# Mixer-output norms: squaring the last output chunk directly from its PSUM bank, with matching changes on the tensor, scalar and vector engines

A Trainium2 kernel in raw Bass, reviewed for correctness before it was run.

## The reference

~~~python
import math
import jax, jax.numpy as jnp
from jax import lax
import numpy as np
D_MODEL = 1024
BATCH = 1
SEQ = 512
DEPTH = 1
N_HEADS = 8
HEAD_DIM = 64
ATT_WIDTH = N_HEADS * HEAD_DIM
PATTERNS = ((128, 1), (512, 4), (2048, 16))
SSM_GROUPS = 16
SSM_GROUP_CH = 16
SSM_WIDTH = SSM_GROUPS * SSM_GROUP_CH
SSM_STATE = 64
D_FF = 2048
CONV_W = 3
IN_WIDTH = 3 * ATT_WIDTH + SSM_WIDTH + 2 * D_MODEL
EPS = 1e-6
NEG_INF = -1e30
def _rmsnorm(x, g):
    x32 = x.astype(jnp.float32)
    y = x32 * lax.rsqrt(jnp.mean(x32 * x32, axis=-1, keepdims=True) + EPS)
    return y.astype(x.dtype) * g
def _modulate(x, g, shift, scale):
    return _rmsnorm(x, g) * (1 + scale[:, None, :]) + shift[:, None, :]
def _alibi_slopes():
    return np.array([2.0 ** (-8.0 * (h + 1) / N_HEADS) for h in range(N_HEADS)], dtype=np.float32)
def _dilated_window_attention(q, k, v, slopes, window, dilation):
    b, s, h, hd = q.shape
    w = window // dilation
    L = s // dilation
    nb = -(-L // w)
    Lp = nb * w
    X = b * dilation
    def to_sub(t):
        t = t.reshape(b, L, dilation, h, hd).transpose(0, 2, 3, 1, 4)
        return t.reshape(X, h, L, hd)
    qs, ks, vs = to_sub(q), to_sub(k), to_sub(v)
    qb = jnp.pad(qs, ((0, 0), (0, 0), (0, Lp - L), (0, 0))).reshape(X, h, nb, w, hd)
    kp = jnp.pad(ks, ((0, 0), (0, 0), (w, Lp - L), (0, 0)))
    vp = jnp.pad(vs, ((0, 0), (0, 0), (w, Lp - L), (0, 0)))
    kb = jnp.concatenate([kp[:, :, :Lp].reshape(X, h, nb, w, hd),
                          kp[:, :, w:].reshape(X, h, nb, w, hd)], axis=3)
    vb = jnp.concatenate([vp[:, :, :Lp].reshape(X, h, nb, w, hd),
                          vp[:, :, w:].reshape(X, h, nb, w, hd)], axis=3)
    a_idx = np.arange(w)[:, None]
    j_idx = np.arange(2 * w)[None, :]
    dist = (w + a_idx - j_idx).astype(np.float32)
    kpos = np.arange(nb)[:, None, None] * w - w + j_idx[None]
    valid = (dist[None] >= 0) & (dist[None] <= w) & (kpos >= 0)
    bias = -(slopes[:, None, None] * dilation) * dist[None]
    scale = HEAD_DIM ** -0.5
    sc = jnp.einsum('xhnqd,xhnkd->xhnqk', qb, kb).astype(jnp.float32) * scale
    sc = jnp.where(valid, sc + bias[:, None], NEG_INF)
    m = jnp.max(sc, axis=-1, keepdims=True)
    p = jnp.exp(sc - m)
    den = jnp.sum(p, axis=-1, keepdims=True)
    o = jnp.einsum('xhnqk,xhnkd->xhnqd', p, vb.astype(jnp.float32)) / den
    lse = (m + jnp.log(den))[..., 0]
    o = o.reshape(X, h, Lp, hd)[:, :, :L].reshape(b, dilation, h, L, hd)
    o = o.transpose(0, 3, 1, 2, 4).reshape(b, s, h, hd)
    lse = lse.reshape(X, h, Lp)[:, :, :L].reshape(b, dilation, h, L)
    lse = lse.transpose(0, 3, 1, 2).reshape(b, s, h)
    return o, lse
def _s5_branch(u, a_re, a_im, log_dt, b_re, b_im, c_re, c_im, d_skip, w_glu, b_glu):
    f32 = jnp.float32
    bsz, s, _ = u.shape
    lr, li = a_re.astype(f32), a_im.astype(f32)
    dt = jnp.exp(log_dt.astype(f32))[:, None]
    mag = jnp.exp(lr * dt)
    ang = li * dt
    ab_re, ab_im = mag * jnp.cos(ang), mag * jnp.sin(ang)
    nr, ni = ab_re - 1.0, ab_im
    den = lr * lr + li * li
    f_re = (nr * lr + ni * li) / den
    f_im = (ni * lr - nr * li) / den
    br, bi = b_re.astype(f32), b_im.astype(f32)
    bb_re = f_re[..., None] * br - f_im[..., None] * bi
    bb_im = f_re[..., None] * bi + f_im[..., None] * br
    ug = u.astype(f32).reshape(bsz, s, SSM_GROUPS, SSM_GROUP_CH)
    bu_re = jnp.einsum('bsgc,gnc->bsgn', ug, bb_re)
    bu_im = jnp.einsum('bsgc,gnc->bsgn', ug, bb_im)
    a_re_t = jnp.broadcast_to(ab_re, bu_re.shape)
    a_im_t = jnp.broadcast_to(ab_im, bu_re.shape)
    def combine(left, right):
        ar1, ai1, xr1, xi1 = left
        ar2, ai2, xr2, xi2 = right
        return (ar2 * ar1 - ai2 * ai1,
                ar2 * ai1 + ai2 * ar1,
                ar2 * xr1 - ai2 * xi1 + xr2,
                ar2 * xi1 + ai2 * xr1 + xi2)
    _, _, xr, xi = lax.associative_scan(combine, (a_re_t, a_im_t, bu_re, bu_im), axis=1)
    y = (jnp.einsum('bsgn,gcn->bsgc', xr, c_re.astype(f32))
         - jnp.einsum('bsgn,gcn->bsgc', xi, c_im.astype(f32))
         + d_skip.astype(f32).reshape(SSM_GROUPS, SSM_GROUP_CH) * ug)
    y = y.reshape(bsz, s, SSM_WIDTH).astype(u.dtype)
    y = jax.nn.gelu(y)
    return y * jax.nn.sigmoid(y @ w_glu + b_glu)
def _hybrid_mixer(u, w_in, b_gate, a_re, a_im, log_dt, b_re, b_im, c_re, c_im,
                  d_skip, w_glu, b_glu, w_proj_att, w_proj_ssm, w_out):
    bsz, s, _ = u.shape
    proj = u @ w_in
    q, k, v, us, g_att, g_ssm = jnp.split(
        proj, [ATT_WIDTH, 2 * ATT_WIDTH, 3 * ATT_WIDTH, 3 * ATT_WIDTH + SSM_WIDTH,
               3 * ATT_WIDTH + SSM_WIDTH + D_MODEL], axis=-1)
    q = q.reshape(bsz, s, N_HEADS, HEAD_DIM)
    k = k.reshape(bsz, s, N_HEADS, HEAD_DIM)
    v = v.reshape(bsz, s, N_HEADS, HEAD_DIM)
    slopes = _alibi_slopes()
    outs, lses = [], []
    for window, dilation in PATTERNS:
        o, lse = _dilated_window_attention(q, k, v, slopes, window, dilation)
        outs.append(o)
        lses.append(lse)
    wts = jax.nn.softmax(jnp.stack(lses, axis=0), axis=0)
    o_att = jnp.sum(wts[..., None] * jnp.stack(outs, axis=0), axis=0)
    o_att = o_att.reshape(bsz, s, ATT_WIDTH).astype(u.dtype)
    y_att = o_att @ w_proj_att
    y_ssm = _s5_branch(us, a_re, a_im, log_dt, b_re, b_im, c_re, c_im,
                       d_skip, w_glu, b_glu) @ w_proj_ssm
    gb_att, gb_ssm = jnp.split(b_gate, 2, axis=-1)
    merged = jax.nn.sigmoid(g_att + gb_att) * y_att + jax.nn.sigmoid(g_ssm + gb_ssm) * y_ssm
    return merged @ w_out
def _conv_ffn(u, w_up, w_conv, b_conv, w_down):
    s = u.shape[1]
    a, val = jnp.split(u @ w_up, 2, axis=-1)
    ap = jnp.pad(a, ((0, 0), (CONV_W - 1, 0), (0, 0)))
    conv = b_conv
    for j in range(CONV_W):
        conv = conv + w_conv[j] * ap[:, CONV_W - 1 - j:CONV_W - 1 - j + s]
    return (jax.nn.silu(conv) * val) @ w_down
def first_inputs(seed: int = 0) -> dict:
    key = jax.random.key(seed)
    ks = jax.random.split(key, 32)
    f32 = jnp.float32
    L, D, G, N, C = DEPTH, D_MODEL, SSM_GROUPS, SSM_STATE, SSM_GROUP_CH
    nrm = lambda k, shape, sc: jax.random.normal(k, shape, f32) * sc
    inp = {}
    inp["x"] = nrm(ks[0], (BATCH, SEQ, D), 1.0)
    inp["c"] = nrm(ks[1], (BATCH, D), 1.0)
    inp["w_ada"] = nrm(ks[2], (L, D, 6 * D), 0.5 * D ** -0.5)
    inp["b_ada"] = nrm(ks[3], (L, 6 * D), 0.02)
    inp["g_mix"] = 1.0 + nrm(ks[4], (L, D), 0.02)
    inp["w_in"] = nrm(ks[5], (L, D, IN_WIDTH), D ** -0.5)
    inp["b_gate"] = nrm(ks[6], (L, 2 * D), 0.02)
    inp["a_re"] = -0.5 + nrm(ks[7], (L, G, N), 0.01)
    inp["a_im"] = jnp.pi * jnp.arange(N, dtype=f32)[None, None, :] + nrm(ks[8], (L, G, N), 0.01)
    inp["log_dt"] = jax.random.uniform(ks[9], (L, G), f32, math.log(1e-3), math.log(1e-1))
    inp["b_re"] = nrm(ks[10], (L, G, N, C), (2 * C) ** -0.5)
    inp["b_im"] = nrm(ks[11], (L, G, N, C), (2 * C) ** -0.5)
    inp["c_re"] = nrm(ks[12], (L, G, C, N), (2 * N) ** -0.5)
    inp["c_im"] = nrm(ks[13], (L, G, C, N), (2 * N) ** -0.5)
    inp["d_skip"] = nrm(ks[14], (L, SSM_WIDTH), 1.0)
    inp["w_glu"] = nrm(ks[15], (L, SSM_WIDTH, SSM_WIDTH), SSM_WIDTH ** -0.5)
    inp["b_glu"] = nrm(ks[16], (L, SSM_WIDTH), 0.02)
    inp["w_proj_att"] = nrm(ks[17], (L, ATT_WIDTH, D), ATT_WIDTH ** -0.5)
    inp["w_proj_ssm"] = nrm(ks[18], (L, SSM_WIDTH, D), SSM_WIDTH ** -0.5)
    inp["w_out"] = nrm(ks[19], (L, D, D), D ** -0.5)
    inp["g_ffn"] = 1.0 + nrm(ks[20], (L, D), 0.02)
    inp["w_up"] = nrm(ks[21], (L, D, 2 * D_FF), D ** -0.5)
    inp["w_conv"] = nrm(ks[22], (L, CONV_W, D_FF), CONV_W ** -0.5)
    inp["b_conv"] = nrm(ks[23], (L, D_FF), 0.02)
    inp["w_down"] = nrm(ks[24], (L, D_FF, D), D_FF ** -0.5)
    inp["g_final"] = 1.0 + nrm(ks[25], (D,), 0.02)
    return inp
def first_block(x, c, w_ada, b_ada, g_mix, w_in, b_gate, a_re, a_im, log_dt, b_re, b_im,
              c_re, c_im, d_skip, w_glu, b_glu, w_proj_att, w_proj_ssm, w_out,
              g_ffn, w_up, w_conv, b_conv, w_down, g_final):
    h = x
    c_act = jax.nn.silu(c)
    for l in range(DEPTH):
        mod = c_act @ w_ada[l] + b_ada[l]
        sh1, sc1, gt1, sh2, sc2, gt2 = jnp.split(mod, 6, axis=-1)
        u = _modulate(h, g_mix[l], sh1, sc1)
        h = h + gt1[:, None, :] * _hybrid_mixer(
            u, w_in[l], b_gate[l], a_re[l], a_im[l], log_dt[l], b_re[l], b_im[l],
            c_re[l], c_im[l], d_skip[l], w_glu[l], b_glu[l],
            w_proj_att[l], w_proj_ssm[l], w_out[l])
        u = _modulate(h, g_ffn[l], sh2, sc2)
        h = h + gt2[:, None, :] * _conv_ffn(u, w_up[l], w_conv[l], b_conv[l], w_down[l])
    return _rmsnorm(h, g_final)
DEPTH_2 = 2
MIX_WIDTH = D_MODEL
ATTN_HEADS = 8
ATTN_HEAD_DIM = 64
ATTN_DIM = ATTN_HEADS * ATTN_HEAD_DIM
CONV_DIM = D_MODEL // 4
CONV_WIDTH = 3
POOL_WINDOWS = (2, 4, 8, 16)
N_POOL_GROUPS = len(POOL_WINDOWS)
POOL_DIM = D_MODEL // 4
POOL_GD = POOL_DIM // N_POOL_GROUPS
D_FF_2 = 2816
Q_BLOCK = 128
RMS_EPS = 1e-6
SPLIT_SIZES = (ATTN_DIM, ATTN_DIM, ATTN_DIM, CONV_DIM, CONV_DIM, CONV_DIM, POOL_DIM)
IN_PROJ_WIDTH = sum(SPLIT_SIZES)
SPLIT_POINTS = tuple(int(v) for v in np.cumsum(SPLIT_SIZES)[:-1])
def _rmsnorm_2(x, g):
    x32 = x.astype(jnp.float32)
    y = x32 * lax.rsqrt(jnp.mean(x32 * x32, axis=-1, keepdims=True) + RMS_EPS)
    return (y * g.astype(jnp.float32)).astype(x.dtype)
def _swiglu(h, w_gate, w_up, w_down):
    return (jax.nn.silu(h @ w_gate) * (h @ w_up)) @ w_down
def _stick_breaking_attention(q, k, v):
    B, S, H, dh = q.shape
    nb = S // Q_BLOCK
    scale = 1.0 / math.sqrt(dh)
    kh = k.transpose(0, 2, 1, 3)
    vh = v.transpose(0, 2, 1, 3)
    q_blocks = q.transpose(0, 2, 1, 3).reshape(B, H, nb, Q_BLOCK, dh).transpose(2, 0, 1, 3, 4)
    k_pos = jnp.arange(S)
    def block(args):
        q_blk, start = args
        q_pos = start + jnp.arange(Q_BLOCK)
        z = jnp.einsum('bhqd,bhkd->bhqk', q_blk, kh).astype(jnp.float32) * scale
        mask = k_pos[None, :] < q_pos[:, None]
        log_keep = jnp.where(mask, jax.nn.log_sigmoid(-z), 0.0)
        between = lax.cumsum(log_keep, axis=3, reverse=True) - log_keep
        a = jnp.where(mask, jnp.exp(jax.nn.log_sigmoid(z) + between), 0.0)
        return jnp.einsum('bhqk,bhkd->bhqd', a.astype(vh.dtype), vh)
    out = lax.map(block, (q_blocks, jnp.arange(nb) * Q_BLOCK))
    return out.transpose(1, 0, 3, 2, 4).reshape(B, S, H * dh)
def _short_conv(gate_b, gate_c, h, conv_w):
    S = h.shape[1]
    u = gate_c * h
    u_pad = jnp.pad(u, ((0, 0), (CONV_WIDTH - 1, 0), (0, 0)))
    y = conv_w[0] * u_pad[:, 0:S] + conv_w[1] * u_pad[:, 1:S + 1] + conv_w[2] * u_pad[:, 2:S + 2]
    return gate_b * y
def _multiscale_pool(p, pool_w, pool_scale):
    B, S, C = p.shape
    p32 = p.astype(jnp.float32).reshape(B, S, N_POOL_GROUPS, POOL_GD)
    cs0 = jnp.pad(jnp.cumsum(p32, axis=1), ((0, 0), (1, 0), (0, 0), (0, 0)))
    count_base = jnp.arange(1, S + 1, dtype=jnp.float32)
    outs = []
    for gi, w in enumerate(POOL_WINDOWS):
        lagged = jnp.pad(cs0[:, :S + 1 - w, gi], ((0, 0), (w - 1, 0), (0, 0)))
        mean = (cs0[:, 1:, gi] - lagged) / jnp.minimum(count_base, w)[None, :, None]
        outs.append(mean - p32[:, :, gi])
    d = jnp.stack(outs, axis=2).astype(p.dtype)
    y = jnp.einsum('bsgc,gcd->bsgd', d, pool_w).reshape(B, S, C)
    return y * pool_scale
def _mixer(h, w_in, conv_w, pool_w, pool_scale, w_out):
    B, S, _ = h.shape
    proj = h @ w_in
    q, k, v, gate_b, gate_c, conv_h, pool_in = jnp.split(proj, SPLIT_POINTS, axis=-1)
    q = q.reshape(B, S, ATTN_HEADS, ATTN_HEAD_DIM)
    k = k.reshape(B, S, ATTN_HEADS, ATTN_HEAD_DIM)
    v = v.reshape(B, S, ATTN_HEADS, ATTN_HEAD_DIM)
    attn = _stick_breaking_attention(q, k, v)
    conv = _short_conv(gate_b, gate_c, conv_h, conv_w)
    pool = _multiscale_pool(pool_in, pool_w, pool_scale)
    return jnp.concatenate([attn, conv, pool], axis=-1) @ w_out
def second_inputs(seed: int = 0) -> dict:
    key = jax.random.key(seed)
    ks = jax.random.split(key, 11)
    f32 = jnp.float32
    x = jax.random.normal(ks[0], (BATCH, SEQ, D_MODEL), f32)
    norm_g = 1.0 + 0.05 * jax.random.normal(ks[1], (DEPTH_2, 6, D_MODEL), f32)
    ffn_w_gate = jax.random.normal(ks[2], (DEPTH_2, 2, D_MODEL, D_FF_2), f32) * D_MODEL ** -0.5
    ffn_w_up = jax.random.normal(ks[3], (DEPTH_2, 2, D_MODEL, D_FF_2), f32) * D_MODEL ** -0.5
    ffn_w_down = jax.random.normal(ks[4], (DEPTH_2, 2, D_FF_2, D_MODEL), f32) * D_FF_2 ** -0.5
    w_in = jax.random.normal(ks[5], (DEPTH_2, D_MODEL, IN_PROJ_WIDTH), f32) * D_MODEL ** -0.5
    conv_w = jax.random.normal(ks[6], (DEPTH_2, CONV_WIDTH, CONV_DIM), f32) * CONV_WIDTH ** -0.5
    pool_w = jax.random.normal(ks[7], (DEPTH_2, N_POOL_GROUPS, POOL_GD, POOL_GD), f32) * POOL_GD ** -0.5
    pool_scale = 1.0 + 0.05 * jax.random.normal(ks[8], (DEPTH_2, POOL_DIM), f32)
    w_out = jax.random.normal(ks[9], (DEPTH_2, MIX_WIDTH, D_MODEL), f32) * MIX_WIDTH ** -0.5
    return {"x": x, "norm_g": norm_g, "ffn_w_gate": ffn_w_gate, "ffn_w_up": ffn_w_up,
            "ffn_w_down": ffn_w_down, "w_in": w_in, "conv_w": conv_w, "pool_w": pool_w,
            "pool_scale": pool_scale, "w_out": w_out}
def second_block(x, norm_g, ffn_w_gate, ffn_w_up, ffn_w_down, w_in, conv_w, pool_w, pool_scale, w_out):
    for l in range(DEPTH_2):
        g = norm_g[l]
        f = _swiglu(_rmsnorm_2(x, g[0]), ffn_w_gate[l, 0], ffn_w_up[l, 0], ffn_w_down[l, 0])
        x = x + 0.5 * _rmsnorm_2(f, g[1])
        m = _mixer(_rmsnorm_2(x, g[2]), w_in[l], conv_w[l], pool_w[l], pool_scale[l], w_out[l])
        x = x + _rmsnorm_2(m, g[3])
        f = _swiglu(_rmsnorm_2(x, g[4]), ffn_w_gate[l, 1], ffn_w_up[l, 1], ffn_w_down[l, 1])
        x = x + 0.5 * _rmsnorm_2(f, g[5])
    return x
def setup_inputs(seed=0):
    out = dict(first_inputs(seed))
    for name, value in second_inputs(seed + 1).items():
        if name != "x":
            out[name + "_2"] = value
    return out
def reference(
    x, c, w_ada, b_ada, g_mix, w_in, b_gate, a_re, a_im, log_dt, b_re, b_im, c_re, c_im, d_skip,
    w_glu, b_glu, w_proj_att, w_proj_ssm, w_out, g_ffn, w_up, w_conv, b_conv, w_down, g_final,
    norm_g_2, ffn_w_gate_2, ffn_w_up_2, ffn_w_down_2, w_in_2, conv_w_2, pool_w_2, pool_scale_2,
    w_out_2,
):
    x = first_block(
        x, c, w_ada, b_ada, g_mix, w_in, b_gate, a_re, a_im, log_dt, b_re, b_im, c_re, c_im,
        d_skip, w_glu, b_glu, w_proj_att, w_proj_ssm, w_out, g_ffn, w_up, w_conv, b_conv,
        w_down, g_final,
    )
    return second_block(
        x, norm_g_2, ffn_w_gate_2, ffn_w_up_2, ffn_w_down_2, w_in_2, conv_w_2, pool_w_2,
        pool_scale_2, w_out_2,
    )
_drawn_inputs = setup_inputs
def setup_inputs(seed=0):
    import zlib
    import numpy as np
    out = dict(_drawn_inputs(seed))
    spreads = {}
    factors = {'g_mix': 8.0,
     'b_gate': 8.0,
     'a_re': 64.0,
     'a_im': 60.408,
     'log_dt': 64.0,
     'b_re': 64.0,
     'b_im': 64.0,
     'c_re': 64.0,
     'c_im': 64.0,
     'b_glu': 8.0,
     'g_ffn': 6.137,
     'b_conv': 8.0}
    for name, (base, spread) in spreads.items():
        noise = np.random.default_rng([zlib.crc32(name.encode()), seed]).standard_normal(out[name].shape)
        drawn = base * np.exp(spread * noise) if base else spread * noise
        out[name] = __import__('jax').numpy.asarray(drawn.astype(out[name].dtype))
    for name, factor in factors.items():
        out[name] = (out[name] * factor).astype(out[name].dtype)
    return out
~~~

## The kernel before

This version passed the check below.

Parts that the change does not touch are left out, as marked.

~~~python
from collections import namedtuple
from contextlib import ExitStack
import concourse.bass as bass
from concourse import mybir
F32 = mybir.dt.float32
F32R = mybir.dt.float32r
ALU = mybir.AluOpType
ACT = mybir.ActivationFunctionType
P = 128
T = 512
D = 1024
DC = D // P
EPS = 1e-6
HEADS, HD = 8, 64
HEAD_PAIRS = HEADS // 2
TB = T // P
ATT_SCALE = HD ** -0.5
LAYERS = 2
SSM_TILES = 8
SSM_CH = 16
STRIDE = 4
CHUNKS = T // STRIDE
HALF1 = 8
HALF2 = 11
RING = HALF2 * P
# ... lines 26 to 29 left out
FIRST_OF_NORM = 1
# ... lines 31 to 34 left out
PAIRS_PER_LAYER = 2 * FFN2_PAIRS + MIX2_PAIRS
COLS = {}
# ... lines 37 to 44 left out
N_COLS = _at
TABS = {}
# ... lines 47 to 51 left out
N_TABS = _at
MASKS = TABS["dist"][0]
CONV_STEPS = 2
WIDEST_FIRST = (3, 2, 1, 0)
POOL_SUMS, PE_SUMS = (0, 3, 5), (1, 2, 4, 6)
NORMS = 3 * LAYERS + 1
TWO_PI_1, TWO_PI_2, TWO_PI_3 = 6.28125, 0.0019350051879882812, 3.0199159819567e-07
INV_TWO_PI = 0.15915494309189535
ROUND_MAGIC = 12582912.0
PI_SAFE, HALF_PI = 3.1415925, 1.5707963267948966
# ... lines 62 to 73 left out
def program(nc, d):
    ctx = ExitStack()
    with ctx:
        def sb(name, shape, dt=F32):
            return ctx.enter_context(nc.sbuf_tensor(name, shape, dt))
        def sem(name):
            return ctx.enter_context(nc.semaphore(name))
# ... lines 81 to 116 left out
        sq, x_acc, ux = slots(0, 2), slot(2), slots(4, 2)
        f_sq, gf_sq, f_acc, cross, cross_acc, gf_acc = (slot(n) for n in range(6))
        root_f, inv_f, inv_u, scaled, gf_total, cross_total, grown = (
            slot(11)[:, 128 + 4 * n:132 + 4 * n] for n in range(7))
# ... lines 121 to 149 left out
        y_chunk = in_h("y_chunk", 21, [SSM_TILES, CHUNKS])
        ada_late = in_h("ada_late", 17, [2 * D])
        ada_in_u = nc.alloc_sbuf_tensor_at("ada_in_u", [P, DC, D], F32, offset=u_at)
        third_hi = nc.alloc_sbuf_tensor_at("third_hi", [P, D], F32R, offset=f_at)
        third_lo = nc.alloc_sbuf_tensor_at("third_lo", [P, D], F32R, offset=f_at + D * 4)
        third_raw = nc.alloc_sbuf_tensor_at("third_raw", [P, D], F32, offset=f_at + 2 * D * 4)
        f_all = f.rearrange("p c t -> p (c t)")
        states = f_all[:, 0:4 * T].rearrange("p (r i k) -> p r i k", r=2, i=SSM_TILES)
        us_chunk = f_all[:, 4 * T:6 * T].rearrange("p (i k) -> p i k", i=SSM_TILES)
        within = f_all[:, 6 * T:8 * T].rearrange("p (i n) -> p i n", i=SSM_TILES)
        B_turn = slot(12, 4).rearrange("p (r i n) -> p r i n", r=2, i=SSM_TILES)
        B_grown = slot(8, 4).rearrange("p (r i m c) -> p r i m c", r=2, i=SSM_TILES, m=STRIDE)
        b_bar = slot(25)[:, 0:2 * SSM_TILES * SSM_CH].rearrange("p (r i c) -> p r i c", r=2, i=SSM_TILES)
        ada_in_f = f.rearrange("p (n c) t -> p n (c t)", c=4)
        ada_first = [[ada_in_u[:, k, :] for k in range(DC)],
                     [ada_in_h[:, k, :] for k in range(6)] + [slot(16, 2), slot(18, 2)]]
        ada_gate = f.rearrange("p (n c) t -> p n (c t)", c=2)
        ada_shift = [ada_late[:], ada_in_f[:, 0, :], ada_in_f[:, 1, :]]
        ada_row = [slot(20)[:, 0:2 * P], slot(20)[:, 2 * P:4 * P], slot(22)]
        gate_sum, shift_sum, gate2_sum = slot(20, 2), slot(18, 4), slot(24, 2)
        x_sq = slots(0, 8)
        banks = [ctx.enter_context(nc.psum_tensor(n, [P, T], F32)) for n in
                 ("unit_bank0", "unit_bank1", "stat_bank", "score0", "score1", "mix0", "mix1", "out_bank")]
        unit_bank, stat_bank, score, mix, out_bank = banks[0:2], banks[2], banks[3:5], banks[5:7], banks[7]
        square_sum, gf_sum, cross_sum = out_bank[:, 0:TB], mix[0][:, 0:TB], mix[0][:, TB:2 * TB]
        root_u = mix[0][:, 3 * TB:4 * TB]
        f_run, gf_run, cross_run = score[0][:], score[1][:], mix[0][:]
        first_f_run, first_gf_run = mix[0][:], mix[1][:]
        z_bank = banks[3:7]
        halves = (slice(0, T // 2), slice(T // 2, T))
        half_bank, half_rows = (unit_bank[1], unit_bank[0]), (stat_bank, mix[0])
        sum_bank = (mix[1], *score, unit_bank[0])
        root_last = out_bank[:, TB:2 * TB]
        carry = stat_bank
        x_ux = mix
        group_bank = (*unit_bank, score[1])
        consts_loaded = sem("consts_loaded")
        x_loaded = sem("x_loaded")
        cols_loaded, masks_loaded = sem("cols_loaded"), sem("masks_loaded")
        ada_loaded = [sem(f"ada_loaded{i}") for i in range(DC)]
        second_loaded = [sem(f"second_loaded{i}") for i in range(DC)]
        third_loaded = sem("third_loaded")
        x0_sums, x0_root, x0_inverse, x0_spread = (
            sem(n) for n in ("x0_sums", "x0_root", "x0_inverse", "x0_spread"))
        zeroed = sem("zeroed")
        raw_loaded = [sem(f"raw_loaded{i}") for i in range(2)]
        first_loaded = [sem(f"first_loaded{i}") for i in range(2)]
        first_hi_ready, first_lo_ready = sem("first_hi_ready"), sem("first_lo_ready")
        half_done, half_taken, half_squared = (sem(n) for n in ("half_done", "half_taken", "half_squared"))
        half_summed, half_root, half_inverse, half_spread = (
            sem(n) for n in ("half_summed", "half_root", "half_inverse", "half_spread"))
        t_ready, x_joined, x_copied = sem("t_ready"), sem("x_joined"), sem("x_copied")
        first_done, first_taken = sem("first_done"), sem("first_taken")
        u_full, u_last, totals_ready = sem("u_full"), sem("u_last"), sem("totals_ready")
        x1_sums, x1_root, x1_inverse, x1_spread = (
            sem(n) for n in ("x1_sums", "x1_root", "x1_inverse", "x1_spread"))
        sums_ready, cross_ready, cross_sums, grown_ready, root_ready, inverse_ready, spread_ready, rstd_ready = (
            sem(n) for n in ("sums_ready", "cross_ready", "cross_sums", "grown_ready", "root_ready",
                             "inverse_ready", "spread_ready", "rstd_ready"))
        hi_ready = sem("hi_ready")
        lo_ready = sem("lo_ready")
        unit_done = sem("unit_done")
        taken = [sem(f"taken{i}") for i in range(2)]
        cact_ready = sem("cact_ready")
# ... lines 214 to 220 left out
        sq_used = sem("sq_used")
        fsq_ready = sem("fsq_ready")
        fsq_added = sem("fsq_added")
        ux_ready = sem("ux_ready")
# ... lines 225 to 283 left out
        CONSTS = 16
        LAST_PAIR = LAYER0 + LAYERS * PAIRS_PER_LAYER
# ... lines 286 to 536 left out
        def _(e):
            def unit(p, s, hi, lo, ks, bank=None, first=0, before=None, signal=True, free=1, begin=True, end=True):
# ... lines 539 to 551 left out
                if signal is True or signal == "last":
                    mm.then_inc(unit_done, 1)
            def from_u(k):
                return u_hi[:, k, :]
# ... lines 556 to 561 left out
            EIGHT = range(DC)
# ... lines 563 to 571 left out
            def group_rest(s, c, last=False):
                mm = e.matmul(group_bank[s][:], group_weights(s)[0][:, c * P:(c + 1) * P], u_lo[:, c, :], start=False,
                              stop=last)
                if last:
                    mm.then_inc(unit_done, 1)
            def group_low(s, c, last=False):
                mm = e.matmul(group_bank[s][:], group_weights(s)[1][:, c * P:(c + 1) * P], u_hi[:, c, :], start=False,
                              stop=last)
                if last:
                    mm.then_inc(unit_done, 1)
            def keep_warm(n, bank=mix[1]):
                for _ in range(n):
                    e.matmul(bank[:, 0:P], tab("ident"), tab("ident"), start=True, stop=True)
# ... lines 585 to 600 left out
            def first_units(q, inserts={}):
# ... lines 602 to 612 left out
                for c in EIGHT:
                    e.wait_ge(uhi_ready, DC * (1 + q) + c + 1)
                    for w in (first_hi, first_lo):
                        for s in range(2):
                            e.matmul(score[s][:], w[:, s, c * P:(c + 1) * P], u_hi[:, c, :],
                                     start=c == 0 and w is first_hi, stop=False)
                    if c:
                        low(c - 1)
# ... lines 621 to 623 left out
            def last_unit(r, p, n_k):
# ... lines 625 to 639 left out
                def sums(hf, src, first):
                    for b in (2 * hf, 2 * hf + 1):
                        mm = e.matmul(square_sum[:, b:b + 1], src[:, b * P:(b + 1) * P], tab("ones", 0, 1),
                                      start=first and b == 2 * hf, stop=not first and b == 2 * hf + 1)
                    return mm
                def sums_of_rest(hf):
                    e.wait_ge(fsq_added, (DC - 1) * (r + 1))
                    sums(hf, f_acc, True)
                def sums_of_last(hf):
                    e.wait_ge(half_squared, hf + 1)
                    sums(hf, gf_sq, False).then_inc(half_summed, 1)
                def first_sums():
                    sums_of_rest(0)
                    sums_of_last(0)
                def half_factor(hf):
                    e.wait_ge(half_inverse, hf + 1)
                    for b in (2 * hf, 2 * hf + 1):
                        mm = e.matmul(half_rows[hf][:, b * P:(b + 1) * P], inv_f[:, b:b + 1].broadcast_to([P, P]),
                                      tab("ident"), start=True, stop=True)
                    mm.then_inc(half_spread, 1)
                def add_x(n):
                    e.matmul(sum_bank[n][:, halves[1]], tab("ident"), x[:, PE_SUMS[n], halves[1]], start=True, stop=False)
                half_products(0, {})
                half_products(1, {3: first_sums, 8: lambda: half_factor(0)})
                sums_of_rest(1)
                for n in range(3):
                    add_x(n)
                sums_of_last(1)
                half_factor(1)
                add_x(3)
                for n, c in enumerate(PE_SUMS):
                    e.wait_ge(t_ready, n + 1)
                    e.matmul(sum_bank[n][:, halves[1]], tab("ident"), f[:, c, halves[1]], start=False,
                             stop=True).then_inc(x_joined, 1)
            def first_norm():
                def sums():
                    e.wait_ge(cross_ready, 1)
                    token_sums(square_sum, f_acc).then_inc(sums_ready, 1)
                    token_sums(gf_sum, gf_acc).then_inc(cross_sums, 1)
                first_units(FIRST_OF_NORM, {3: sums, 4: lambda: spread(1, inv_f, stat_bank),
                                            6: lambda: spread(2, inv_u, mix[1])})
            def norm(r):
                e.wait_ge(fsq_added, (DC - 1) * (r + 1))
                token_sums(square_sum, f_acc, last=False)
                keep_warm(3)
                e.wait_ge(fsq_ready, 2 * DC * r + 2 * (DC - 1) + 1)
                token_sums(square_sum, f_sq, first=False).then_inc(sums_ready, 1)
                keep_warm(3)
                spread(2 * r + 1, inv_f, stat_bank)
                e.wait_ge(cross_ready, r + 1)
                mm = token_sums(gf_sum, gf_acc)
                if r:
                    mm = token_sums(cross_sum, cross_acc)
                mm.then_inc(cross_sums, 1)
                keep_warm(4)
                first_units(FIRST_OF_NORM + r, {6: lambda: spread(2 * r + 2, inv_u, mix[1])})
            def h_chunk(h0):
                return lambda c: e.wait_ge(h_ready, h0 + c + 1)
            def down(p0, h0, n_k, pairs=DC // 2):
                with e.Fori(0, pairs) as i:
                    unit(p0 + i, 0, from_h, from_h_lo, range(n_k), before=h_chunk(h0))
                    unit(p0 + i, 1, from_h, from_h_lo, range(n_k))
            def turn_v(free, free_at, src_sem, src_at, done):
                e.wait_ge(free, free_at)
                e.wait_ge(src_sem, src_at)
                for i in range(TB):
                    mm = e.transpose(out_bank[:, i * P:(i + 1) * P], vT_st[:, i * P:(i + 1) * P], tab("ident"))
                mm.then_inc(done, 1)
            def mixer2(l):
                pm = mix2(l)
                def values(j):
                    J = HEAD_PAIRS * l + j
                    e.wait_ge(v2_ready, J + 1)
                    e.wait_ge(a_ready, 8 * J + 2 * TB)
                    for i in range(TB):
# ... lines 715 to 719 left out
                def head_pair(j):
                    J = HEAD_PAIRS * l + j
# ... lines 722 to 1022 left out
        def _(e):
            def settled():
                e.wait_ge(cols_loaded, 16)
                e.wait_ge(consts_loaded, CONSTS)
            def refill(p, s, n=D):
                if not isinstance(p, int) or p > 0:
                    e.wait_ge(unit_done, 2 * p + s - 1)
                loads = p + 1 if s or (isinstance(p, int) and p == 0) else p
                e.wait_ge(raw_loaded[s], 16 * loads)
                e.activation(w_hi[:, s, 0:n], raw[:, s, 0:n], ACT.Copy).then_inc(hi_ready, 1)
            def square(q, c):
                if c >= 2:
                    e.wait_ge(sq_used, DC * q + c - 1)
                e.activation(sq[:, c % 2, :], x[:, c, :], ACT.Square).then_inc(sq_ready, 1)
            def token_root(out, src):
                e.activation(out, src, ACT.Sqrt, bias=eps[:], scale=1.0 / D).then_inc(root_ready, 1)
            def f_squares(p, s, part, c, g):
                e.wait_ge(taken[s], p + 2)
                settled()
                fc = part[:, bass.ds(c, 1), :].rearrange("p a t -> p (a t)")
                e.activation(f_sq, fc, ACT.Square).then_inc(fsq_ready, 1)
                if g is not None:
                    e.activation(gf_sq, fc, ACT.Square, scale=g(c)).then_inc(fsq_ready, 1)
            def first_high(q, s):
                e.wait_ge(first_loaded[s], 16 * (q + 1))
                e.activation(first_hi[:, s, :], first_raw[:, s, :], ACT.Copy).then_inc(first_hi_ready, 1)
            def norm(r, p, part, g):
                ahead = r < NORMS - 1
                g = g if ahead else None
                def pair(i):
                    for s in range(2):
                        refill(p + i + 1, s, D if r in (2, 5) or r == 0 else RING)
                        f_squares(p + i, s, part, 2 * i + s, g)
                with e.Fori(0, DC // 2 - 2) as i:
                    pair(i)
                if ahead:
                    first_high(FIRST_OF_NORM + r, 0)
                pair(DC // 2 - 2)
                p = p + DC // 2 - 1
                if ahead:
                    first_high(FIRST_OF_NORM + r, 1)
                    refill(p + 1, 0)
                f_squares(p, 0, part, DC - 2, g)
                if not ahead:
                    for hf, cs in enumerate(halves):
                        e.wait_ge(half_taken, hf + 1)
                        e.activation(gf_sq[:, cs], part[:, DC - 1, cs], ACT.Square).then_inc(half_squared, 1)
                        at = slice(2 * hf, 2 * hf + 2)
                        e.wait_ge(half_summed, hf + 1)
                        e.activation(root_last[:, at], square_sum[:, at], ACT.Sqrt, bias=eps[:],
                                     scale=1.0 / D).then_inc(half_root, 1)
                    def store(n):
                        c = PE_SUMS[n]
                        e.wait_ge(x_copied, n + 1)
                        e.dma_start(d["out"][c][:, halves[1]], x[:, c, halves[1]]).then_inc(out_stored, 16)
                    for n, c in enumerate(PE_SUMS):
                        e.wait_ge(x_joined, n + 1)
                        e.activation(x[:, c, halves[1]], sum_bank[n][:, halves[1]], ACT.Copy).then_inc(x_copied, 1)
                        if n:
                            store(n - 1)
                    store(len(PE_SUMS) - 1)
                    return
                f_squares(p, 1, part, DC - 1, g)
                e.wait_ge(sums_ready, r + 1)
                token_root(root_f, square_sum)
                for c in range(DC):
                    e.wait_ge(x_ready, DC * r + c + 1)
                    gain = col("norm_g", 2 * r * DC + c)
                    e.activation(u_hi[:, c, :], x[:, c, :], ACT.Identity, scale=gain).then_inc(uhi_ready, 1)
                    if c == 0:
                        e.wait_ge(cross_sums, r + 1)
                        n = 2 * TB if r else TB
                        e.activation(totals[:, 0:n], mix[0][:, 0:n], ACT.Copy).then_inc(totals_ready, 1)
                    if c < DC - 2:
                        e.activation(u_all[:, c, :], x[:, c, :], ACT.Identity, scale=gain).then_inc(u_full, 1)
                    if c == 3:
                        e.wait_ge(grown_ready, r + 1)
                        token_root(root_u, x_sum)
                refill(p + 1, 1)
                e.wait_ge(spread_ready, 2 * r + 2)
                e.activation(rstd[:], mix[1][:], ACT.Copy).then_inc(rstd_ready, 1)
            def first_norm(p):
                def high(p, s, c):
                    e.wait_ge(taken[s], p + 2)
                    settled()
                    xc = x[:, bass.ds(c, 1), :].rearrange("p a t -> p (a t)")
                    uc = u_hi[:, bass.ds(c, 1), :].rearrange("p a t -> p (a t)")
                    e.activation(uc, xc, ACT.Identity, scale=final_gain[:, bass.ds(c, 1)]).then_inc(uhi_ready, 1)
                def squares(p, s, c):
                    high(p, s, c)
                    xc = x[:, bass.ds(c, 1), :].rearrange("p a t -> p (a t)")
                    e.activation(f_sq, xc, ACT.Square).then_inc(fsq_ready, 1)
                    e.activation(gf_sq, xc, ACT.Square, scale=col("g_final", c)).then_inc(fsq_ready, 1)
                def pair(i):
                    for s in range(2):
# ... lines 1118 to 1153 left out
            for c in range(DC):
                e.activation(x_sq[:, c, :], x[:, c, :], ACT.Square).then_inc(x_squared, 1)
            def take_row(used, m, row):
                e.wait_ge(ada_used, used)
                e.activation(ada_row[m], row, ACT.Copy).then_inc(row_ready, 1)
            e.wait_ge(x0_sums, 1)
            e.activation(root_x, score[1][:, 0:TB], ACT.Sqrt, bias=eps[:], scale=1.0 / D).then_inc(x0_root, 1)
            take_row(DC, 0, out_bank[:, 0:2 * P])
            for s in range(2):
# ... lines 1163 to 1173 left out
            for s in range(2):
                e.wait_ge(unit_done, s + 1)
                e.activation(us[:, s, :].rearrange("p (s k) -> p s k", s=STRIDE),
                             unit_bank[s].rearrange("p (k s) -> p s k", s=STRIDE), ACT.Copy).then_inc(taken[s], 1)
            def stage_q(bank):
                e.activation(q_st, bank[:], ACT.Copy, scale=-ATT_SCALE).then_inc(taken[0], 1)
            refill(in_pair(0, 1), 0)
            stage_q(group_bank[2])
# ... lines 1182 to 1191 left out
            def heads(j):
                def exps(n):
                    b, h = divmod(n, 2)
                    W = (b + 1) * P
                    e.wait_ge(s_biased, 8 * j + n + 1)
                    e.activation(nsc[:, h, 0:W], nsc[:, h, 0:W], ACT.Exp, bias=stat[:, n:n + 1],
                                 scale=-1.0).then_inc(p_ready, 1)
                def divide(n):
                    b, h = divmod(n, 2)
                    W = (b + 1) * P
                    e.wait_ge(p_weighted, 8 * j + n + 1)
                    e.activation(nsc[:, h, 0:W], nsc[:, h, 0:W], ACT.Identity,
                                 scale=stat[:, 16 + n:17 + n]).then_inc(p_scaled, 1)
                last = j == HEAD_PAIRS - 1
                refill(in_pair(j, 1), 1)
                e.activation(k_st, unit_bank[1][:], ACT.Copy).then_inc(taken[1], 1)
                refill(in_pair(j, 2), 0)
                e.activation(vT_st, unit_bank[0][:], ACT.Copy).then_inc(taken[0], 1)
                if j:
                    take_out(j - 1)
# ... lines 1212 to 1268 left out
            def squares_along(q, p0, refills):
# ... lines 1270 to 1279 left out
                for hf, cs in enumerate(halves):
                    if hf:
                        e.wait_ge(taken[1], p0 + DC // 2 + 1)
                    else:
                        e.wait_ge(x_half_taken, 1)
                    e.activation(sq[:, (DC - 1) % 2, cs], x[:, DC - 1, cs], ACT.Square).then_inc(x_half_squared, 1)
                take_row(2 * DC + 1, 2, score[0][:])
            e.preload_act_table_set("sqrt_and_others")
            squares_along(0, OUT1, DC - 1)
            e.wait_ge(x1_sums, 1)
            e.activation(root_f, square_sum, ACT.Sqrt, bias=eps[:], scale=1.0 / D).then_inc(x1_root, 1)
            e.wait_ge(mod_ready, 3)
            for c in range(DC):
# ... lines 1293 to 1299 left out
            for half in range(2):
                p0 = FFN1 + half * FFN1_HALF
                def hidden1(i, first=False):
# ... lines 1303 to 1307 left out
                    else:
                        e.wait_ge(unit_done, 2 * (p0 + i) + 1)
                    e.wait_ge(prep_ready, 2)
                    e.activation(a_pad[:, 2:T + 2], banks[0][:], ACT.Copy).then_inc(first_taken if first else taken[0], 1)
# ... lines 1312 to 1331 left out
            for l in range(LAYERS):
                for s_ffn in range(2):
# ... lines 1334 to 1374 left out
                    for j in range(HEAD_PAIRS):
                        J = HEAD_PAIRS * l + j
                        def size(h, n):
                            b = WIDEST_FIRST[n]
                            W = (b + 1) * P
                            e.wait_ge(z_done, 8 * J + TB * h + n + 1)
                            e.activation(softp[:, b, 0:W], z_bank[b][:, 0:W], ACT.Abs).then_inc(act_step, 1)
                        def shrunk(h, n, step):
                            b = WIDEST_FIRST[n]
                            az = softp[:, b, 0:(b + 1) * P]
                            e.wait_ge(act_step, 8 * (2 * J + h) + step)
                            e.activation(az, az, ACT.Exp, scale=-1.0).then_inc(act_step, 1)
                        def log(h, n, step):
                            b = WIDEST_FIRST[n]
# ... lines 1389 to 1426 left out
                    for m in range(2):
                        e.wait_ge(pool_done, 2 * l + m + 1)
                        settled()
                        e.activation(h_hi[:, 6 + m, :], score[m][:], ACT.Identity,
                                     scale=col("pool_scale", 2 * l + m)).then_inc(phi_ready, 1)
                    refill(pm + MIX2_IN, 1)
                    e.preload_act_table_set("sqrt_and_others")
                    norm(3 * l + 2, pm + MIX2_IN, f, post_gain(3 * l + 2))
        @block.vector
        def _(e):
            step = Steps(e, vec_step)
            def settled():
                e.wait_ge(cols_loaded, 16)
                e.wait_ge(consts_loaded, CONSTS)
# ... lines 1441 to 1522 left out
            def grow(out, n, re, im, conj, parts=(0, 1), scratch=(21, 23)):
                def many(ap):
                    return ap[:, :, None, :].broadcast_to([P, SSM_TILES, n, SSM_CH])
                def power(part):
                    return lam[:, part, :, 0:n][:, :, :, None].broadcast_to([P, SSM_TILES, n, SSM_CH])
                p1, p2 = (arena[:, at * T:at * T + 128 * n].rearrange("p (i m c) -> p i m c", i=SSM_TILES, m=n)
# ... lines 1529 to 1552 left out
            def take_reduced(m, bank, at, n):
                e.wait_ge(mod_turned, m + 1)
                step(e.tensor_tensor(mod[:, at:at + n], bank[:, 0:n], col("b_ada", at, n), ALU.add))
            def amplify(n, g_name, scale):
                step(e.scalar_tensor_tensor(amp[:, 8 * n:8 * n + 8], mod[:, scale:scale + 8], 1.0,
                                            col(g_name, 0, 8), ALU.add, ALU.mult))
# ... lines 1559 to 1656 left out
            def heads(j):
                def score_bias(n):
                    b, h = divmod(n, 2)
                    W = (b + 1) * P
# ... lines 1661 to 1664 left out
                def weigh(n):
                    b, h = divmod(n, 2)
                    W = (b + 1) * P
# ... lines 1668 to 1736 left out
            for i in range(DC // 2):
                for s in range(2):
# ... lines 1739 to 1741 left out
                    e.wait_ge(sig_ready, c + 1)
                    e.wait_ge(unit_done, 2 * p + s + 1)
                    step(e.tensor_tensor(stat_bank[:], score[s][:], g_ssm, ALU.mult))
                    e.tensor_tensor(slot(25), unit_bank[s][:], g_att, ALU.mult).then_inc(taken[s], 1)
                    e.wait_ge(taken[s], p + 2)
                    e.tensor_tensor(out_bank[:], stat_bank[:], slot(25), ALU.add).then_inc(merged_ready, 1)
# ... lines 1748 to 1752 left out
            def take_update(p, s, c, gate):
                xc = flat(x[:, bass.ds(c, 1), :])
                e.wait_ge(unit_done, 2 * p + s + 1)
                e.scalar_tensor_tensor(xc, unit_bank[s][:], mod[:, bass.ds(gate + c, 1)], xc, ALU.mult,
                                       ALU.add).then_inc(taken[s], 1)
            def last_update(p, gate):
                c = DC - 1
                e.wait_ge(unit_done, 2 * p + 2)
                for cs, done in zip(halves, (x_half_taken, taken[1])):
                    e.scalar_tensor_tensor(x[:, c, cs], unit_bank[1][:, cs], mod[:, gate + c:gate + c + 1], x[:, c, cs],
# ... lines 1763 to 1795 left out
            for half in range(2):
                p0 = FFN1 + half * FFN1_HALF
                def hidden1(i, first=False):
# ... lines 1799 to 1814 left out
                    else:
                        e.wait_ge(unit_done, 2 * (p0 + i) + 2)
                        e.tensor_tensor(ffn_h, unit_bank[1][:], ffn_s, ALU.mult).then_inc(taken[1], 1)
                    e.wait_ge(hhi_ready, c + 1)
                    e.tensor_tensor(flat(h_lo[:, bass.ds(i, 1), :]), ffn_h, as32(flat(h_hi[:, bass.ds(i, 1), :])),
# ... lines 1820 to 1834 left out
            def last_halves(g):
# ... lines 1836 to 1840 left out
                def inverse(hf):
                    at = slice(2 * hf, 2 * hf + 2)
                    e.wait_ge(half_root, hf + 1)
                    e.reciprocal(inv_f[:, at], root_last[:, at]).then_inc(half_inverse, 1)
                def scale(hf, c, out, done):
                    cs = halves[hf]
                    e.scalar_tensor_tensor(out, f[:, c, cs], g(c), half_rows[hf][:, cs], ALU.mult,
# ... lines 1848 to 1851 left out
                for c in range(DC):
                    if c == 2:
                        half_take(1)
                    if c == 6:
                        inverse(1)
                    scale(0, c, f[:, c, halves[0]], f_scaled)
                e.wait_ge(half_spread, 2)
                for c in range(DC - 1):
                    scale(1, c, f[:, c, halves[1]], f_scaled if c in POOL_SUMS else t_ready)
                c, cs = DC - 1, halves[1]
                step(e.scalar_tensor_tensor(unit_bank[1][:, cs], f[:, c, cs], g(c), half_rows[1][:, cs], ALU.mult,
                                            ALU.mult))
                e.tensor_tensor(x[:, c, cs], unit_bank[1][:, cs], x[:, c, cs], ALU.add).then_inc(x_ready, 1)
            def norm(r, p, take, part, g, update):
                ahead, crossed = r < NORMS - 1, 0 < r < NORMS - 1
                e.wait_ge(unit_done, 2 * p + 1)
                e.memset(f_run, 0.0)
                if ahead:
                    e.memset(gf_run, 0.0)
                if crossed:
                    e.memset(cross_run, 0.0)
                start, calls = step.at, step.calls
                def row(ap, c):
                    return flat(ap[:, bass.ds(c, 1), :])
                def add_gf(c, out):
                    e.wait_ge(fsq_ready, 2 * (DC * r + c) + 2)
                    step(e.tensor_tensor(out, gf_run, gf_sq, ALU.add))
                def cross_of(c, fc):
                    settled()
                    step(e.scalar_tensor_tensor(cross, row(x, c), g(c), fc, ALU.mult, ALU.mult))
                def add_cross(out):
                    step(e.tensor_tensor(out, cross_run, cross, ALU.add))
                def chunk(p, s, c, ahead_of_last=0):
                    e.wait_ge(unit_done, 2 * p + s + 1)
                    direct = crossed and take is take_new and ahead_of_last != 1
                    if direct:
                        cross_of(c, unit_bank[s][:])
                    take(p, s, c)
                    if crossed and not direct:
                        e.wait_ge(taken[s], p + 2)
                        cross_of(c, row(f, c))
                    if crossed:
                        add_cross(cross_acc if ahead_of_last == 1 else cross_run)
                    if ahead_of_last == 1:
                        return
                    e.wait_ge(fsq_ready, 2 * DC * r + (2 if ahead else 1) * c + 1)
                    step(e.tensor_tensor(f_acc if ahead_of_last == 2 else f_run, f_run, f_sq, ALU.add))
                    if ahead:
                        add_gf(c, gf_run)
                    e.sem_inc(fsq_added, 1)
                with e.Fori(0, DC // 2 - 1) as i:
                    turn = step.enter(i, 2 * ((2 if crossed else 0) + 1 + ahead))
                    for s in range(2):
                        chunk(p + i, s, 2 * i + s)
                step.at = turn + (DC // 2 - 1) * 2 * ((2 if crossed else 0) + 1 + ahead)
                p = p + DC // 2 - 1
                chunk(p, 0, DC - 2, 2)
                if not ahead:
                    last_halves(g)
                    return
                chunk(p, 1, DC - 1, 1)
                e.wait_ge(root_ready, 2 * r + 1)
                e.reciprocal(inv_f, root_f).then_inc(inverse_ready, 1)
                add_gf(DC - 1, gf_acc)
                e.sem_inc(cross_ready, 1)
                e.wait_ge(spread_ready, 2 * r + 1)
# ... lines 1918 to 1927 left out
            def take_x(p, s, c):
                xc = flat(x[:, bass.ds(c, 1), :])
                e.scalar_tensor_tensor(xc, unit_bank[s][:], mod[:, bass.ds(40 + c, 1)], xc, ALU.mult,
                                       ALU.add).then_inc(taken[s], 1)
            def take_f(p, s, c):
                fc = flat(f[:, bass.ds(c, 1), :])
                e.tensor_tensor(fc, unit_bank[s][:], fc, ALU.add).then_inc(taken[s], 1)
            def take_new(p, s, c):
                settled()
                e.tensor_copy(flat(f[:, bass.ds(c, 1), :]), unit_bank[s][:]).then_inc(taken[s], 1)
            def first_norm(p):
                e.wait_ge(unit_done, 2 * p + 1)
                e.memset(first_f_run, 0.0)
                e.memset(first_gf_run, 0.0)
                start = step.at
                def chunk(p, s, c, own=True, final=False):
                    e.wait_ge(unit_done, 2 * p + s + 1)
                    take_x(p, s, c)
                    xc, hi, lo = (flat(ap[:, bass.ds(c, 1), :]) for ap in (x, u_hi, u_lo))
                    e.wait_ge(uhi_ready, 2 * DC + c + 1)
                    settled()
                    e.scalar_tensor_tensor(lo, xc, final_gain[:, bass.ds(c, 1)], as32(hi), ALU.mult,
                                           ALU.subtract).then_inc(u_ready if own else u_last, 1)
                    e.wait_ge(fsq_ready, 2 * c + 1)
                    step(e.tensor_tensor(f_acc if final else first_f_run, first_f_run, f_sq, ALU.add))
                    e.wait_ge(fsq_ready, 2 * c + 2)
                    step(e.tensor_tensor(gf_acc if final else first_gf_run, first_gf_run, gf_sq, ALU.add))
                    e.sem_inc(cross_ready if final else fsq_added, 1)
# ... lines 1956 to 1977 left out
            def post_norm(g):
                def update(c):
                    step(e.scalar_tensor_tensor(unit_bank[c % 2][:], f[:, c, :], g(c), stat_bank[:], ALU.mult,
                                                ALU.mult))
                    e.tensor_tensor(x[:, c, :], unit_bank[c % 2][:], x[:, c, :], ALU.add).then_inc(x_ready, 1)
                return update
            first_norm(p0 + HALF1)
            for l in range(LAYERS):
                def f_out(p0):
                    with e.Fori(0, DC // 2) as i:
                        for s in range(2):
                            e.wait_ge(unit_done, 2 * (p0 + i) + s + 1)
                            take_new(p0 + i, s, 2 * i + s)
                for s_ffn in range(2):
# ... lines 1992 to 2023 left out
                    A, B = padded[:, 0, :], padded[:, 1, :]
                    Z = 16
# ... lines 2026 to 2048 left out
                    def take(p, s, out):
                        e.wait_ge(unit_done, 2 * p + s + 1)
                        e.tensor_tensor(out, unit_bank[s][:], rstd[:], ALU.mult).then_inc(taken[s], 1)
                    def take_q(j):
                        p = pm + 2 * j
                        e.wait_ge(unit_done, 2 * p + 1)
                        e.scalar_tensor_tensor(q_st, unit_bank[0][:], ATT_SCALE, rstd[:], ALU.mult,
                                               ALU.mult).then_inc(taken[0], 1)
# ... lines 2057 to 2059 left out
                    def head_pair(j):
                        J = HEAD_PAIRS * l + j
# ... lines 2062 to 2145 left out
def _tiles(w):
    K, F = w.shape
# ... lines 2148 to 2219 left out
def kernel(**inputs):
# ... lines 2221 to 2225 left out
    d = {k: nc.dram_tensor(f"in_{k}", v.shape, F32, kind="ExternalInput").ap() for k, v in arrays.items()}
    d["out"] = nc.dram_tensor("out", (DC, P, T), F32, kind="ExternalOutput").ap()
# ... lines 2228 to 2231 left out
~~~

## The change

In the two norms that follow the mixers (`MIXER_NORMS = (2, 5)`), the square of the last output chunk sits on the critical path to the token sums. ScalarE now squares it straight from `unit_bank[1]` as soon as the matmul is done, instead of waiting for VectorE to copy the chunk into `f`. VectorE holds its own read of that bank until the square is finished, so the two engines do not meet in the bank. The gained square still reads the copied chunk, and TensorE drops one warm-up burst because the wait it covered is now shorter.

~~~diff
--- before.py
+++ after.py
@@ -176,8 +176,9 @@
         f_run, gf_run, cross_run = score[0][:], score[1][:], mix[0][:]
         first_f_run, first_gf_run = mix[0][:], mix[1][:]
         z_bank = banks[3:7]
         halves = (slice(0, T // 2), slice(T // 2, T))
+        MIXER_NORMS = (2, 5)
         half_bank, half_rows = (unit_bank[1], unit_bank[0]), (stat_bank, mix[0])
         sum_bank = (mix[1], *score, unit_bank[0])
         root_last = out_bank[:, TB:2 * TB]
         carry = stat_bank
@@ -680,9 +681,10 @@
                                             6: lambda: spread(2, inv_u, mix[1])})
             def norm(r):
                 e.wait_ge(fsq_added, (DC - 1) * (r + 1))
                 token_sums(square_sum, f_acc, last=False)
-                keep_warm(3)
+                if r not in MIXER_NORMS:
+                    keep_warm(3)
                 e.wait_ge(fsq_ready, 2 * DC * r + 2 * (DC - 1) + 1)
                 token_sums(square_sum, f_sq, first=False).then_inc(sums_ready, 1)
                 keep_warm(3)
                 spread(2 * r + 1, inv_f, stat_bank)
@@ -1081,9 +1083,17 @@
                         if n:
                             store(n - 1)
                     store(len(PE_SUMS) - 1)
                     return
-                f_squares(p, 1, part, DC - 1, g)
+                if r in MIXER_NORMS:
+                    e.wait_ge(unit_done, 2 * p + 2)
+                    settled()
+                    e.activation(f_sq, unit_bank[1][:], ACT.Square).then_inc(fsq_ready, 1)
+                    e.wait_ge(taken[1], p + 2)
+                    settled()
+                    e.activation(gf_sq, part[:, DC - 1, :], ACT.Square, scale=g(DC - 1)).then_inc(fsq_ready, 1)
+                else:
+                    f_squares(p, 1, part, DC - 1, g)
                 e.wait_ge(sums_ready, r + 1)
                 token_root(root_f, square_sum)
                 for c in range(DC):
                     e.wait_ge(x_ready, DC * r + c + 1)
@@ -1883,8 +1893,10 @@
                     step(e.tensor_tensor(out, cross_run, cross, ALU.add))
                 def chunk(p, s, c, ahead_of_last=0):
                     e.wait_ge(unit_done, 2 * p + s + 1)
                     direct = crossed and take is take_new and ahead_of_last != 1
+                    if ahead_of_last == 1 and r in MIXER_NORMS:
+                        e.wait_ge(fsq_ready, 2 * DC * r + 2 * (DC - 1) + 1)
                     if direct:
                         cross_of(c, unit_bank[s][:])
                     take(p, s, c)
                     if crossed and not direct:
~~~

## The check

The check is the build for the chip, then a run in the instruction-level simulator with its race detector on. The run must end, and the outputs must be finite and agree with the reference within bounds. The ways it can end:

A. it passes
B. a data race: two accesses to the same memory (SBUF, PSUM or DRAM) that nothing orders, a PSUM bank conflict among them
C. a semaphore race: a wait that different increments can meet, or an increment or clear that is not ordered with a wait and can change what the wait sees
D. deadlock or hang: instructions wait on each other for ever, whether the build finds the cycle, the simulator stops, or the run times out
E. NaN or inf turns up in an output or on the way
F. wrong values: finite, but they differ from the reference by more than the check allows
G. a read of memory that was never written or still holds another tile's data, or an access out of bounds
H. the build refuses the kernel: no space, an operand or instruction that the hardware rules do not allow, or a check of the builder such as low-precision accumulation
I. the chip stops the program with an error

## The review, before the run

Notation: c is the output chunk, and p is the last pair. Chunk 6 is unit (p,0) in `unit_bank[0]`, and chunk 7 is unit (p,1) in `unit_bank[1]`.

**`unit_bank[1]`, chunk 7.** TensorE writes it. ScalarE reads after `e.wait_ge(unit_done, 2 * p + 2)`. VectorE now waits for `fsq_ready` at `2 * DC * r + 2 * (DC - 1) + 1` before `take`. For this chunk `direct` is false, so `cross_of` reads `f` after `taken`, not the bank. The two readers are ordered, so there is no bank conflict. Later writers of the bank, `post_norm` among them, come after VectorE's wait. Safe.

**`fsq_ready` counts.** Chunks 0 to 6 give 14 increments, the new square gives 16r+15, and the gained square gives 16r+16. VectorE's new wait and TensorE's wait both want 16r+15; `add_gf(DC - 1, …)` wants 16r+16. Only ScalarE's stream increments it. Safe.

**Deadlock.** The new square needs only unit (p,1). Its weights were refilled in `pair(DC // 2 - 2)`, and `refill(p + 1, 0)` needs `unit_done` at 2p+1 and `raw_loaded[0]`, neither of which waits for the square. VectorE waits for the square, and ScalarE then waits for `taken[1]` at p+2. There is no cycle.

**`gf_sq`.** Its chunk 7 write still follows `e.wait_ge(taken[1], p + 2)`. VectorE issues that take after its chunk 6 `add_gf`, which is stepped. Safe.

**Values and shapes.** The mixer output is one pass, so `take_new` should be a plain copy and squaring the bank equals squaring `f`. Operands are `[P, T]` F32, and ScalarE may read PSUM.

**`keep_warm(3)`.** It only writes scratch columns of `mix[1]`. Removing it takes away no semaphore operation.

**`f_sq`: the place that deserves the least trust.** It is one slot, reused for every chunk. ScalarE writes it for chunk 6. VectorE reads it in `step(e.tensor_tensor(f_acc if ahead_of_last == 2 else f_run, f_run, f_sq, ALU.add))`. ScalarE then overwrites it for chunk 7.

Before the change, the overwrite sat behind `e.wait_ge(taken[s], p + 2)` in `f_squares`. VectorE's take of chunk 7 follows its stepped read of chunk 6, so that wait protected both the copied input and the reuse of `f_sq`.

Now the overwrite waits only for `unit_done` at 2p+2 and for the constant loads in `settled()`. Tracing what that proves about VectorE:
- Unit (p,1) needs its bank free, which should be `taken[1]` at p+1, the take of chunk 5.
- ScalarE's own `f_squares(p, 0, …)` waited for `taken[0]` at p+2, the take of chunk 6. That take comes before the `f_sq` read of chunk 6.
- The weights come from `hi_ready` and `lo_ready`; nothing visible ties these to chunk 6's addition.
- `fsq_added` is incremented after the read, but TensorE waits for it only in `norm(r)`, after unit (p,1). ScalarE does not wait for it here.

So VectorE's chunk 6 read and ScalarE's chunk 7 write of `f_sq` are unordered, in r=2 and again in r=5. The new VectorE wait comes after the read in VectorE's program and points the wrong way to protect it.

In time, the matmuls of unit (p,1) probably outlast VectorE's few operations on chunk 6, so the numbers would likely be right. That is luck rather than order, and a detector that follows semaphores should report it. A ScalarE wait for `fsq_added` at `(DC - 1) * (r + 1)` before the square would close the gap.

The remaining doubt is a dependency in the lines left out, in `unit` or in the producer of `lo_ready`.

Chances: A 12%, B 80%, C 3%, D 2%, E 0.5%, F 1.5%, G 0.5%, H 0.5%, I 0%.

Forecast: B

## The result

The version failed with a data race.

~~~text
RaceCondition: Single-core race (core 0)
WRITE(arena) without proper synchronization with prior op READ(arena) which is DVE instruction #1040, but this WRITE is only synchronized with DVE instructions through #1038.
Prior Instruction I-13026 : DVE TensorTensor wait:S[fsq_ready]>=45 out=[dt.float32@arena_set+1024:[[13312, 128], [1, 512]]] in=[dt.float32@score0_set:[[512, 128], [1, 512]], dt.float32@arena_set:[[13312, 128], [1, 512]]] op=AluOpType.add  update:S[vec_step]++1
Current Instruction I-9615 : ACT Activation wait:S[consts_loaded]>=16 out=[dt.float32@arena_set:[[13312, 128], [1, 512]]] in=[dt.float32@unit_bank1_set:[[512, 128], [1, 512]], 0, 1, 0] func=ActivationFunctionType.Square  update:S[fsq_ready]++1
~~~

## The repair

A later version passed the same check. Against the failing version:

~~~diff
--- before.py
+++ after.py
@@ -1079,18 +1079,19 @@
                         e.dma_start(d["out"][c][:, halves[1]], x[:, c, halves[1]]).then_inc(out_stored, 16)
                     for n, c in enumerate(PE_SUMS):
                         e.wait_ge(x_joined, n + 1)
                         e.activation(x[:, c, halves[1]], sum_bank[n][:, halves[1]], ACT.Copy).then_inc(x_copied, 1)
                         if n:
                             store(n - 1)
                     store(len(PE_SUMS) - 1)
                     return
                 if r in MIXER_NORMS:
+                    e.wait_ge(fsq_added, (DC - 1) * (r + 1))
                     e.wait_ge(unit_done, 2 * p + 2)
                     settled()
                     e.activation(f_sq, unit_bank[1][:], ACT.Square).then_inc(fsq_ready, 1)
                     e.wait_ge(taken[1], p + 2)
                     settled()
                     e.activation(gf_sq, part[:, DC - 1, :], ACT.Square, scale=g(DC - 1)).then_inc(fsq_ready, 1)
                 else:
                     f_squares(p, 1, part, DC - 1, g)
                 e.wait_ge(sums_ready, r + 1)
~~~

## Why

**The fault.** `f_sq` is a single buffer, `slot(0)` of the arena. ScalarE writes one chunk's squares into it, VectorE adds them to the running sum, and ScalarE writes the next chunk's squares over them. The change let the last overwrite start too early:

- `e.wait_ge(unit_done, 2 * p + 2)`
- `settled()`
- `e.activation(f_sq, unit_bank[1][:], ACT.Square).then_inc(fsq_ready, 1)`

In the version before, `f_squares(p, 1, part, DC - 1, g)` began with `e.wait_ge(taken[s], p + 2)`. For chunk 7 VectorE signals `taken[1]` in its take, which stands after its addition for chunk 6. For this square that one wait therefore protected two things: the copied chunk in `f`, and the reuse of `f_sq`. Reading the PSUM bank directly made the first unnecessary, and the second went with it. `unit_done` is raised by TensorE, and nothing in the printed code ties it to VectorE's addition for chunk 6.

**The message.** VectorE's wait for the addition is `2 * DC * r + (2 if ahead else 1) * c + 1`. With r = 2 and c = 6 it is 32 + 12 + 1 = 45, as printed. The output at `arena_set+1024` is slot 2, `f_acc`, which in VectorE's `norm` only `ahead_of_last == 2` selects. So the reader is chunk 6 of norm 2: `f_run` in `score0` plus `f_sq` at arena offset 0. The writer is the Square from `unit_bank1` into offset 0. The printed `consts_loaded` wait comes from `settled()`.

ScalarE last heard from VectorE through `taken[0]` at p + 2, in `f_squares(p, 0, …)`. If `take` is `take_new` here and only datapath instructions are numbered, chunk 6 runs cross product, copy, cross addition, square addition. The addition is #1040, so the copy that raises `taken[0]` is #1038, which fits "only synchronized with DVE instructions through #1038". The call that passes `take` is left out, so this step is a fit and not a proof.

VectorE's own new wait, `fsq_ready` at `2 * DC * r + 2 * (DC - 1) + 1` (47 for r = 2), stands after that addition. It orders the two reads of `unit_bank[1]` and cannot protect `f_sq`.

**The repair.** The two versions differ by one line, `e.wait_ge(fsq_added, (DC - 1) * (r + 1))`, placed before the square. VectorE runs `e.sem_inc(fsq_added, 1)` after each of chunks 0 to 6, seven times a norm, so the value 21 is reached in norm 2 only after chunk 6's addition. If `step`, whose lines are left out, holds the increment until the addition has completed, as the passed check suggests, the wait orders the overwrite after the read, so it cures the fault rather than silencing the check. The same line serves norm 5, with 42.

It makes no cycle. Chunk 6 on VectorE needs `fsq_ready` at 45 and 46, both raised by ScalarE in `f_squares(p, 0, …)` ahead of the new wait. VectorE's wait for 47 comes after its increment of `fsq_added`.

The reduced `keep_warm`, the gained square and the VectorE wait are the same in both versions and have no part in the failure.

**Not settled.** The failing run reports only norm 2. Norm 5 has the same code, but its race is not run. Whether the repaired form is still faster than the original is not shown.

## On a chip

It could do harm: the Trainium skill's architecture overview says that engines are independent processors and that unsynchronised access to the same memory is a real hazard, and nothing in the code orders these two. If ScalarE's write overtook VectorE's read, part of chunk 7's squares would be summed in place of chunk 6's and the norm's scale would be finite but wrong. Whether unit (p,1)'s matmuls usually last long enough to hide it is measured nowhere above.

## The review in hindsight

The review named the buffer, both instructions and the letter. The deciding step was asking what the removed wait had protected besides its obvious purpose: "so that wait protected both the copied input and the reuse of `f_sq`". It then listed what each remaining wait proves about VectorE and the furthest point it could prove was `taken[0]` at p+2, "the take of chunk 6", which comes before the read. That agrees with the gap in the message between #1038 and #1040.

It also saw that the new VectorE wait "points the wrong way". The wait it proposed, `fsq_added` at `(DC - 1) * (r + 1)`, is the line the later version added. Its claim for r=5 follows from the same code, though the run stopped at r=2. No step in it is contradicted by the run.

## What to carry to other kernels

When a consumer is moved to an earlier source and its old wait is dropped, list everything that wait ordered, including the reuse of the output buffer and not only the arrival of the input. For a single-slot buffer, find the semaphore that is raised once the previous reader's read has completed, not merely been issued, and check that the next writer waits for that value. A wait added on the reader's side after the read does not protect the buffer from the writer.
